# A change to a kernel

A Trainium2 kernel in raw Bass. Each change is traced through the code before it is run; then its result is given, and at the end why.

## The inputs

From the reference program:

~~~python
D_MODEL = 1024
BATCH = 1
SEQ = 256
DEPTH = 1
CHUNK = 64
Q_BLOCK = 128
POOL_WINDOWS = (2, 4, 8, 16)
N_POOL_GROUPS = len(POOL_WINDOWS)
POOL_WIDTH = D_MODEL // 2
POOL_GROUP = POOL_WIDTH // N_POOL_GROUPS
N_HEADS = 4
HEAD_DIM = D_MODEL // 16
V_HEAD_DIM = 2 * HEAD_DIM
QK_WIDTH = N_HEADS * 2 * HEAD_DIM
ATTN_WIDTH = N_HEADS * V_HEAD_DIM
ROT_DIM = HEAD_DIM // 4
ROPE_THETA = 500000.0
N_BRANCHES = 2
IN_WIDTH = POOL_WIDTH + 2 * QK_WIDTH + ATTN_WIDTH + N_BRANCHES * D_MODEL
N_EXPERTS = 32
TOP_K = 4
D_EXPERT = D_MODEL
SWIGLU_LIMIT = 7.0
SWIGLU_ALPHA = 1.702
NORM_EPS = 1e-6
kernel_name = "hybrid_pool_diffattn_moe_block"
_drawn_inputs = setup_inputs
def setup_inputs(seed: int = 0) -> dict:
    key = jax.random.key(seed)
    ks = jax.random.split(key, 26)
    f32 = jnp.float32
    nrm = lambda k, shape, sc: jax.random.normal(k, shape, f32) * sc
    L, D, E, F = DEPTH, D_MODEL, N_EXPERTS, D_EXPERT
    return {
        "x": nrm(ks[0], (BATCH, SEQ, D), 1.0),
        "mix_norm_g": 1.0 + nrm(ks[1], (L, D), 0.05),
        "w_in": nrm(ks[2], (L, D, IN_WIDTH), D ** -0.5),
        "b_branch_gate": nrm(ks[3], (L, N_BRANCHES * D), 0.02),
        "pool_w": nrm(ks[4], (L, N_POOL_GROUPS, POOL_GROUP, POOL_GROUP), POOL_GROUP ** -0.5),
        "pool_scale": 1.0 + nrm(ks[5], (L, POOL_WIDTH), 0.1),
        "pool_up": nrm(ks[6], (L, POOL_WIDTH, D), POOL_WIDTH ** -0.5),
        "q_norm_g": 1.0 + nrm(ks[7], (L, HEAD_DIM), 0.05),
        "k_norm_g": 1.0 + nrm(ks[8], (L, HEAD_DIM), 0.05),
        "lambda_q1": nrm(ks[9], (L, HEAD_DIM), 0.1),
        "lambda_k1": nrm(ks[10], (L, HEAD_DIM), 0.1),
        "lambda_q2": nrm(ks[11], (L, HEAD_DIM), 0.1),
        "lambda_k2": nrm(ks[12], (L, HEAD_DIM), 0.1),
        "subln_g": 1.0 + nrm(ks[13], (L, V_HEAD_DIM), 0.05),
        "attn_up": nrm(ks[14], (L, ATTN_WIDTH, D), ATTN_WIDTH ** -0.5),
        "w_out": nrm(ks[15], (L, D, D), D ** -0.5),
        "ffn_norm_g": 1.0 + nrm(ks[16], (L, D), 0.05),
        "router_w": nrm(ks[17], (L, D, E), D ** -0.5),
        "router_b": nrm(ks[18], (L, E), 0.01),
        "exp_w_gate": nrm(ks[19], (L, E, D, F), D ** -0.5),
        "exp_b_gate": nrm(ks[20], (L, E, F), 0.02),
        "exp_w_up": nrm(ks[21], (L, E, D, F), D ** -0.5),
        "exp_b_up": nrm(ks[22], (L, E, F), 0.02),
        "exp_w_down": nrm(ks[23], (L, E, F, D), F ** -0.5),
        "exp_b_down": nrm(ks[24], (L, E, D), 0.02),
    }
def setup_inputs(seed=0):
    import zlib
    import numpy as np
    out = dict(_drawn_inputs(seed))
    spreads = {}
    factors = {'b_branch_gate': 3.16,
     'lambda_k1': 5.419,
     'exp_b_gate': 7.054,
     'exp_b_up': 8.0,
     'exp_b_down': 6.691}
    for name, (base, spread) in spreads.items():
        noise = np.random.default_rng([zlib.crc32(name.encode()), seed]).standard_normal(out[name].shape)
        drawn = base * np.exp(spread * noise) if base else spread * noise
        out[name] = __import__('jax').numpy.asarray(drawn.astype(out[name].dtype))
    for name, factor in factors.items():
        out[name] = (out[name] * factor).astype(out[name].dtype)
    return out
~~~

## The kernel

This version passes the check below. Parts that the changes do not touch are left out, as marked.

~~~python
from contextlib import ExitStack
import numpy as np
import concourse.bass as bass
from concourse import mybir
ALU = mybir.AluOpType
ACT = mybir.ActivationFunctionType
AX = mybir.AxisListType
F32 = mybir.dt.float32
F32R = mybir.dt.float32r
BF16 = mybir.dt.bfloat16
I32 = mybir.dt.int32
U32 = mybir.dt.uint32
P = 128
D = 1024
S = 256
NT = S // P
NC = D // P
HEADS, HD, VD = 4, 64, 128
QK = HEADS * 2 * HD
POOLW = 512
NG = 4
PAD = 16
CHUNK = 64
ROT = HD // 4
# ... lines 25 to 27 left out
EPS = 1e-6
LIMIT, ALPHA = 7.0, 1.702
LAM_INIT = 0.8 - 0.6
MASKED = -1e30
HALF = 512
SLOTS = 8
PIECE = NC * HALF
BLOCK = 64
ROUNDS = S // BLOCK
UNROLL = 4
STEPS = E // UNROLL
# ... lines 39 to 45 stand in the diff
    c[:, C_TRI:C_TRI + P] = np.triu(np.ones((P, P)))
    c[:, C_ONES:C_ONES + P] = 1.0
    c[:, C_IOTA:C_IOTA + BLOCK] = np.arange(BLOCK)
    c[:, C_MINUS] = -((np.arange(P) // E) % 2)
    for g in range(NG):
        c[:, C_INV + 16 * g:C_INV + 16 * (g + 1)] = 1.0 / np.minimum(np.arange(1, 17), 2 << g)
    inv = (np.float32(500000.0) ** (-np.arange(0, ROT, 2, dtype=np.float32) / np.float32(ROT))).astype(np.float32)
    ang = np.arange(S, dtype=np.float32)[:, None] * inv[None, :]
    for t in range(NT):
# ... lines 55 to 57 left out
def build(nc, A, consts, out):
    with ExitStack() as ctx:
        def sb(name, shape, dt=F32):
            return ctx.enter_context(nc.sbuf_tensor(name, shape, dt))
        def sem(name):
            return ctx.enter_context(nc.semaphore(name))
        ps = ctx.enter_context(nc.psum_tensor("ps", [P, 8, HALF], F32))
        with ExitStack() as same_place:
            ring_r = [same_place.enter_context(nc.sbuf_tensor(f"ring_r{k}", [P, PIECE], F32R)) for k in range(SLOTS)]
        ring = sb("ring", [P, SLOTS, PIECE])
        xt = sb("xt", [P, NT, D])
        qk_tok = xt[:].rearrange("p t (w c) -> p w t c", w=2)
        con = sb("con", [P, C_WIDTH])
        cols = sb("cols", [P, R_ROWS])
        gain = sb("gain", [P, 2, 4])
        small = sb("small", [P, 256])
        with nc.sbuf_tensor("arena_r", [P, ARENA], F32R) as arena_r:
            pass
        arena = sb("arena", [P, ARENA])
# ... lines 77 to 82 stand in the diff
            at = taken[0]
            taken[0] += n
            assert taken[0] <= ARENA, taken[0]
            return arena[:, at:at + n]
        places = {}
        hT = part(NC * S).rearrange("p (c s) -> p c s", c=NC)
        places["q"] = taken[0]
        qT = part(HEADS * S).rearrange("p (h s) -> p h s", h=HEADS)
        places["k"] = taken[0]
        kT = part(HEADS * S).rearrange("p (h s) -> p h s", h=HEADS)
        places["gate"] = taken[0]
        gate = part(2 * NC * S).rearrange("p (c s) -> p c s", c=2 * NC)
        vtok = part(NT * 512).rearrange("p (t c) -> p t c", t=NT)
        places["u"] = taken[0]
        uT = part(NG * (S + PAD)).rearrange("p (g s) -> p g s", g=NG)
        places["p"] = taken[0]
        pT = part(NG * S).rearrange("p (g s) -> p g s", g=NG)
        sums = part(2 * (S + PAD)).rearrange("p (b s) -> p b s", b=2)
        prob = part(2 * 2 * S).rearrange("p (b m s) -> p b m s", b=2, m=2)
        diff = part(2 * S).rearrange("p (b s) -> p b s", b=2)
        diffT = part(2 * S).rearrange("p (b s) -> p b s", b=2)
        otok_flat = part(NT * 512)
        otok = otok_flat.rearrange("p (t c) -> p t c", t=NT)
        def pair(hi, lo, chunks):
            return tuple(arena_r[:, a:a + chunks * S].rearrange("p (c s) -> p c s", c=chunks) for a in (hi, lo))
        o_split = pair(places["q"], places["k"], HEADS)
        y_split = pair(places["u"], places["p"], NG)
        m_split = pair(places["gate"], places["gate"] + NC * S, NC)
# ... lines 111 to 116 stand in the diff
        gk = part(HD)
        poolw = part(NG * P).rearrange("p (g d) -> p g d", g=NG)
        rw = part(NC * E).rearrange("p (c e) -> p c e", c=NC)
        rb = part(E)
        h2 = hT.rearrange("p c s -> p (c s)").rearrange("p (t d) -> p t d", t=NT)
        taken[0] = NC * S
        x2T = part(NC * S).rearrange("p (c s) -> p c s", c=NC)
        h_in = part(2 * NC * BLOCK).rearrange("p (b c h s) -> p b c h s", b=2, c=4, h=2)
# ... lines 125 to 132 left out
        pickT = part(S)
# ... lines 134 to 167 left out
        ss = small[:, 0:2]
        rstd = small[:, 2:4]
        qss = small[:, 8:40].rearrange("p (i g) -> p i g", i=4)
        qrs = small[:, 40:72].rearrange("p (i g) -> p i g", i=4)
        lam2 = small[:, 136:138]
        neglam = small[:, 138:139]
        mx = small[:, 140:144].rearrange("p (b m) -> p b m", b=2)
        den = small[:, 200:216].rearrange("p (u m) -> p u m", m=2)
        rden = small[:, 216:224]
# ... lines 177 to 182 stand in the diff
        subln8 = small[:, 184:185]
        psum4 = small[:, 188:190]
        ss2 = small[:, 196:200].rearrange("p (t h) -> p t h", t=NT)
        cnt = small[0:1, 192:193]
        cnt2 = small[0:1, 194:196]
        ropeb = sb("ropeb", [P, 8, 16])
        params = ([(gq, A["q_norm_g"][0:1, :].broadcast_to([P, HD])), (gk, A["k_norm_g"][0:1, :].broadcast_to([P, HD]))]
                  + [(lamv[:, i, :], A[n][0:1, :].broadcast_to([P, HD]))
                     for i, n in enumerate(("lambda_q1", "lambda_q2", "lambda_k1", "lambda_k2"))]
                  + [(poolw, A["pool_w"][0].rearrange("g c d -> c g d")),
                     (rw, A["router_w"][0].rearrange("(c p) e -> p c e", p=P)),
                     (rb, A["router_b"][0:1, :].broadcast_to([P, E]))])
        rows = [(R_MIXG, A["mix_norm_g"].rearrange("l (c p) -> (l c) p", p=P)),
                (R_BGATE, A["b_branch_gate"].rearrange("l (c p) -> (l c) p", p=P)),
                (R_PSCALE, A["pool_scale"].rearrange("l (c p) -> (l c) p", p=P)),
                (R_SUBLN, A["subln_g"]),
                (R_FFNG, A["ffn_norm_g"].rearrange("l (c p) -> (l c) p", p=P))]
        PARAMS = len(params)
        slot_in = [sem(f"slot_in{i}") for i in range(SLOTS)]
        piece_done = sem("piece_done")
        zero_col = sem("zero_col")
        x_in = [sem(f"x_in{t}") for t in range(NT)]
# ... lines 205 to 210 stand in the diff
        dve_step = sem("dve_step")
        pool_step = sem("pool_step")
        cols_T = sem("cols_T")
        cols_ready = sem("cols_ready")
# ... lines 215 to 221 stand in the diff
        h_lo = sem("h_lo")
        w_hi = sem("w_hi")
        w_lo = sem("w_lo")
        y_hi = sem("y_hi")
        strip_done = sem("strip_done")
        strip_free = [sem("strip_free0"), sem("strip_free1")]
        qk_var = sem("qk_var")
        qk_std = sem("qk_std")
# ... lines 230 to 293 left out
        w_in = A["w_in"][0].rearrange("(c p) n -> p c n", p=P)
        w_out = A["w_out"][0].rearrange("(c p) n -> p c n", p=P)
# ... lines 296 to 299 left out
        front = ([w_in[:, :, 512 + 512 * i:1024 + 512 * i] for i in range(3)] + [w_in[:, :, 0:512]]
                 + [w_in[:, :, 2048 + 512 * i:2560 + 512 * i] for i in range(2)]
                 + [whole(A["pool_up"][0])]
                 + [w_in[:, :, 3072 + 512 * i:3584 + 512 * i] for i in range(2)]
                 + [whole(A["attn_up"][0])] + [cut(w_out, 0), cut(w_out, 1)])
        Q_P, K_P, V_P, U_P, GA_P, PUP_P, GB_P, AUP_P, WO_P = 0, 1, 2, 3, 4, 6, 7, 9, 10
        FRONT = len(front)
# ... lines 307 to 309 left out
        LAND, HIS, H_SLOT = 4, 3, 7
        SPLIT = [K_P, V_P, U_P, GA_P, GA_P + 1, PUP_P, GB_P, GB_P + 1, AUP_P, WO_P, WO_P + 1]
        def hi_slot(n):
            return LAND + SPLIT.index(n) % HIS
        GB1, WO1 = GB_P + 1, WO_P + 1
        ORDER = [GB1 % LAND, H_SLOT, AUP_P % LAND, hi_slot(AUP_P), WO_P % LAND, hi_slot(WO_P), WO1 % LAND, hi_slot(WO1)]
        LEFT_BY = [GB1, GB1, AUP_P, AUP_P, WO_P, WO_P, WO1, WO1]
        assert sorted(ORDER) == list(range(SLOTS))
        BEFORE = [len([n for n in range(FRONT) if n % LAND == k]) for k in ORDER]
        def as_chunks(ap, wide):
            return ap.rearrange("p (c n) -> p c n", c=4 if wide else NC)
        def front_slot(n, wide=False):
            return as_chunks(ring[:, n % LAND, :], wide)
        def split_piece(n):
            return ring_r[hi_slot(n)][:], ring_r[n % LAND][:]
        def split_slot(n, wide=False):
            return tuple(as_chunks(ap, wide) for ap in split_piece(n))
        def slot(n):
            return as_chunks(ring[:, ORDER[n % SLOTS], :], True)
        h_split = tuple(ring_r[H_SLOT][:, NC * S * i:NC * S * (i + 1)].rearrange("p (c s) -> p c s", c=NC)
# ... lines 330 to 337 left out
        strips = ([("qkv", i) for i in range(6)] + [("u", g) for g in range(NG)]
                  + [("gate", c) for c in range(NC - 1)] + [("group", i) for i in range(2)] + [("gate", NC - 1)]
                  + [("pup", c) for c in range(NC)] + [("gate", NC + c) for c in range(NC)]
# ... lines 341 to 349 left out
            eng.wait_ge(strip_free[strip_no[s] % 2], strip_no[s] // 2 + 1)
        def front_piece_free(eng, n):
            last = {Q_P: ("qkv", 1), K_P: ("qkv", 3), V_P: ("qkv", 5), U_P: ("u", 3), GA_P: ("gate", 3),
                    GA_P + 1: ("gate", 7), PUP_P: ("pup", NC - 1), GB_P: ("gate", 11), GB_P + 1: ("gate", 15),
                    AUP_P: ("aup", NC - 1)}
            if n in last:
                strip_wait(eng, last[n])
            else:
# ... lines 358 to 369 stand in the diff
                    front_piece_free(sp, n - LAND)
                sp.dma_start(front_slot(n, wide=src.shape[1] == 4), src).then_inc(slot_in[n % LAND], 16)
                if n == PUP_P + LAND:
                    for k, name in enumerate(("exp_b_gate", "exp_b_up", "exp_b_down")):
                        for row in range(4):
                            half = row // 2
                            sp.dma_start(bias_raw[E * row:E * (row + 1), k, :],
                                         A[name][0][:, HALF * half:HALF * (half + 1)]).then_inc(bias_in, 16)
                if n == GB_P + 1:
                    sp.wait_ge(qk_T, 4)
                    for t in range(NT):
                        sp.dma_start(xt[:, t, :], A["x"][0, P * t:P * (t + 1), :]).then_inc(x_again, 16)
            def expert_pieces(step, at, first=False):
                for j in range(UNROLL):
                    for m, name in enumerate(("exp_w_gate", "exp_w_up", "exp_w_down")):
                        w = A[name][0].rearrange("e (h p c) n -> p e h (c n)", h=2, p=P)
                        for half in range(2):
                            n = PIECES_PER_EXPERT * j + 2 * m + half
                            if first and n < SLOTS:
                                front_piece_free(sp, LEFT_BY[n])
                            else:
                                sp.wait_ge(piece_done, at * (UNROLL * PIECES_PER_EXPERT) + (n - SLOTS + 1))
                            src = w[:, bass.ds(step * UNROLL + j, 1), half:half + 1, :]
                            src = src.rearrange("p e h n -> p (e h n)")
                            sp.dma_start(ring[:, ORDER[n % SLOTS], :], src).then_inc(slot_in[ORDER[n % SLOTS]], 16)
            expert_pieces(0, 0, first=True)
            with sp.Fori(1, STEPS) as step:
                expert_pieces(step, step)
            sp.wait_ge(rounds_ready, 1)
            rounds = sp.value_load(rounds_i[0:1, 0:1], min_val=1, max_val=ROUNDS)
            with sp.If(rounds > 1):
                with sp.Fori(1, rounds) as r:
                    with sp.Fori(0, STEPS) as step:
                        expert_pieces(step, r * STEPS + step)
            for t in range(NT):
                for half in range(2):
                    part_cols = slice(HALF * half, HALF * (half + 1))
                    sp.wait_ge(out_ready, 2 * t + half + 1)
                    sp.dma_start(out[0, P * t:P * (t + 1), part_cols], xt[:, t, part_cols]).then_inc(out_done, 16)
            sp.wait_ge(out_done, 16 * 2 * NT)
        @block.tensor
        def _(pe):
            mm, tr = nc.tensor.matmul, nc.tensor.transpose
            ALL = slice(None)
            def piece_wait(n):
                pe.wait_ge(slot_in[n % LAND], 16 * (n // LAND + 1))
# ... lines 416 to 418 left out
            def mm3(dst, a, b, start, stop):
                mm(dst, a[0], b[1], start=start, stop=False)
                mm(dst, a[1], b[0], start=False, stop=False)
                return mm(dst, a[0], b[0], start=False, stop=stop)
            def both(ops, *at):
                return tuple(ap[at] for ap in ops)
            def strip_start(s):
                n = strip_no[s]
# ... lines 427 to 455 stand in the diff
                        if t == 0 and c % 2 == 0:
                            split_wait(piece, c // 2)
                        last = mm3(strip_bank(s), both(h_split, ALL, c, tokens), both(split_slot(piece), ALL, c),
                                   start=(c == 0), stop=(c == NC - 1))
                    last.then_inc(strip_done, 1)
            for w in range(2):
                pe.wait_ge(qk_ready, NT * (w + 1))
                for t in range(NT):
                    for h in range(HEADS):
                        last = tr(ps[:, 4 + 2 * w + t, P * h:P * (h + 1)], qk_tok[:, w, t, P * h:P * (h + 1)], ident)
                    last.then_inc(qk_T, 1)
            def by_channel(s, piece, cc):
                strip_start(s)
                columns = slice(P * cc, P * (cc + 1))
                dst = strip_bank(s)[:, 0:S]
                for c in range(NC):
                    if cc == 0 and c % 2 == 0:
                        split_wait(piece, c // 2)
                    last = mm3(dst, both(split_slot(piece), ALL, c, columns), both(h_split, ALL, c),
# ... lines 475 to 478 left out
            def gate_strip(c):
                by_channel(("gate", c), (GA_P if c < NC else GB_P) + (c % NC) // 4, c % 4)
            def group_maps():
                pe.wait_ge(par_in, 16 * PARAMS)
                pe.wait_ge(pooled, NG)
                for i in range(2):
                    s = ("group", i)
                    strip_start(s)
                    for g in range(2):
                        last = mm(strip_bank(s)[:, S * g:S * (g + 1)], poolw[:, 2 * i + g, :], pT[:, 2 * i + g, :],
# ... lines 489 to 493 left out
            for step in range(STEPS_ATT):
                if step < len(units):
# ... lines 496 to 503 left out
                    for m in range(2):
                        b = 4 + 2 * (step % 2) + m
                        rows = slice(HD * m, HD * (m + 1))
                        mm(ps[:, b, 0:keys], qT[rows, h, P * t:P * (t + 1)], kT[rows, h, 0:keys],
                           start=True, stop=True)
                    for m in range(2):
                        b = 4 + 2 * (step % 2) + m
                        last = mm(ps[:, b, keys - CHUNK:keys], mask_q[:], mask_k[:],
# ... lines 512 to 516 left out
                if 1 <= step <= len(units):
# ... lines 518 to 521 left out
                    for kc in range(t + 1):
                        last = tr(ps[:, 2, P * kc:P * (kc + 1)], diff[:, (step - 1) % 2, P * kc:P * (kc + 1)], ident)
                    last.then_inc(diff_T, 1)
                if step >= 2:
# ... lines 526 to 532 left out
                    for kc in range(t + 1):
                        last = mm(ps[:, 3, VD * h:VD * (h + 1)], diffT[:, step % 2, P * kc:P * (kc + 1)],
                                  vtok[:, kc, VD * h:VD * (h + 1)], start=(kc == 0), stop=(kc == t))
                    last.then_inc(o_done, 1)
            def up(kind, piece, src):
                for m in range(NC):
                    strip_start((kind, m))
                    for k in range(4):
                        if m == 0:
                            split_wait(piece, k)
# ... lines 543 to 600 left out
            for b in range(4):
                mm(ps[:, b, :], zrow[:, 0:P], zrow[:], start=True, stop=True)
            pe.wait_ge(chosen_ready, 1)
            mm(ps[:, 5, 0:E], tri, chosen[:, 0, :], start=True, stop=True)
            mm(ps[:, 5, E:2 * E], ones, chosen[:, 0, :], start=True, stop=False)
            mm(ps[:, 5, E:2 * E], tri, chosen[:, 1, :], start=False, stop=True).then_inc(rank_done, 1)
            for t in range(NT):
                last = mm(ps[0:1, 7, 0:E], ones[:, 0:1], chosen[:, t, :], start=(t == 0), stop=(t == NT - 1))
            last.then_inc(rank_done, 1)
            def gather(buf):
                for t in range(NT):
                    for half in range(2):
                        last = mm(ps[BLOCK * half:BLOCK * (half + 1), 6, :], pick[:, buf, t, :],
                                  h2[:, t, HALF * half:HALF * (half + 1)], start=(t == 0), stop=(t == NT - 1))
                last.then_inc(gathered, 1)
            def turn(bank, src):
                for c in range(4):
                    last = tr(ps[:, bank, P * c:P * (c + 1)], src[:, P * c:P * (c + 1)], ident)
                return last
            def scatter(signal=None):
                for t in range(NT):
                    for half in range(2):
                        rows = slice(BLOCK * half, BLOCK * (half + 1))
                        last = mm(ps[:, 2 * t + half, :], pickT[rows, P * t:P * (t + 1)], y_e[rows, :],
# ... lines 625 to 636 left out
            with pe.Fori(0, rounds) as r:
                with pe.Fori(0, STEPS) as step:
                    done = (r * STEPS + step) * UNROLL
                    landed = (r * STEPS + step) * (16 * UNROLL * PIECES_PER_EXPERT // SLOTS)
                    for j in range(UNROLL):
                        buf = j % 2
                        def product(k, bank, src):
                            n = PIECES_PER_EXPERT * j + k
                            pe.wait_ge(slot_in[ORDER[n % SLOTS]], landed + 16 * (BEFORE[n % SLOTS] + n // SLOTS + 1))
                            for c in range(4):
                                for half in range(2):
                                    last = mm(ps[BLOCK * half:BLOCK * (half + 1), bank, :], src[:, c, k % 2, :],
# ... lines 649 to 651 left out
                        def biases(k, bank):
                            mm(ps[:, bank, :], this_e[:, buf].rearrange("p h s -> p (h s)"), bias_rows[:, k, :],
# ... lines 654 to 668 left out
                        for t in range(NT):
                            last = tr(ps[:, 5, P * t:P * (t + 1)], pickw[:, buf, t].rearrange("p h s -> p (h s)"), ident)
# ... lines 671 to 673 left out
                        pe.wait_ge(actT_ready, done + (j + 1))
                        biases(2, 7)
                        product(4, 7, actT)
                        product(5, 7, actT)
            pe.wait_ge(pickT_ready, rounds * E + 1)
            pe.wait_ge(y_ready, rounds * E + 1)
            scatter(signal=scattered)
        @block.scalar
# ... lines 682 to 696 stand in the diff
                    act.wait_ge(slot_in[n % LAND], 16 * (n // LAND + 1))
                    if k >= HIS:
                        front_piece_free(act, SPLIT[k - HIS])
                hi, _lo = split_piece(n)
                nc.scalar.copy(quarter(hi, q), quarter(ring[:, n % LAND, :], q)).then_inc(w_hi, 1)
            def hi_parts(n):
                for q in range(PARTS):
# ... lines 704 to 712 stand in the diff
                if i == 2:
                    hi_parts(V_P)
                s = ("qkv", i)
                strip_wait(act, s)
                if t == 0 and w == 0:
                    act.wait_ge(h_T, 4)
                nc.scalar.copy(qk_tok[:, w, t, :], strip_bank(s))
                if i >= 2:
                    act.wait_ge(qk_var, i - 1)
                strip_release(fn(squares[:, i % 2, :], strip_bank(s), ACT.Square), s)
                act.wait_ge(qk_var, i + 1)
                fn(qrs[:, i, :], qrs[:, i, :], ACT.Sqrt).then_inc(qk_std, 1)
            hi_parts(U_P)
            for t in range(NT):
                s = ("qkv", 4 + t)
                strip_wait(act, s)
                strip_release(nc.scalar.copy(vtok[:, t, :], strip_bank(s)), s)
# ... lines 730 to 732 left out
            fn(lam2, lam2, ACT.Exp).then_inc(lam_exp, 1)
            for t in range(NT):
                act.wait_ge(qk_T, t + 1)
                nc.scalar.copy(qT[:, :, P * t:P * (t + 1)],
                               ps[:, 4 + t, :].rearrange("p (h s) -> p h s", h=HEADS)).then_inc(q_moved, 1)
            def u_copy(g):
                s = ("u", g)
                strip_wait(act, s)
                strip_release(nc.scalar.copy(uT[:, g, PAD:], strip_bank(s)[:, 0:S]), s)
            def gate_tanh(c):
                s = ("gate", c)
                strip_wait(act, s)
                strip_release(fn(gate[:, c, :], strip_bank(s)[:, 0:S], ACT.Tanh, bias=hgate[:, c:c + 1], scale=0.5), s)
            def group_hi():
                for i in range(2):
                    s = ("group", i)
                    strip_wait(act, s)
                    if i == 0:
                        act.wait_ge(pooled, NG)
                    for g in range(2):
                        last = fn(y_split[0][:, 2 * i + g, :], strip_bank(s)[:, S * g:S * (g + 1)], ACT.Copy,
                                  scale=phalf[:, 2 * i + g:2 * i + g + 1])
# ... lines 755 to 760 left out
            def head_squares(t):
                act.wait_ge(o_done, HEADS * (t + 1))
                if t == 0:
                    nc.scalar.copy(otok[:, t, :], ps[:, 3, :])
                fn(junk[:, t, 0:HALF], ps[:, 3, :], ACT.Square).then_inc(o_ready, 1)
            for step in range(STEPS_ATT):
                b = step % 2
                if step < len(units):
# ... lines 769 to 771 left out
                    for m in range(2):
                        fn(prob[:, b, m, 0:keys], ps[:, 4 + 2 * b + m, 0:keys], ACT.Exp, bias=mx[:, b, m:m + 1],
# ... lines 774 to 777 left out
                if 1 <= step <= len(units):
                    t, h = units[step - 1]
                    act.wait_ge(diff_T, step)
                    nc.scalar.copy(diffT[:, (step - 1) % 2, 0:P * (t + 1)], ps[:, 2, 0:P * (t + 1)]).then_inc(diffT_ready, 1)
# ... lines 782 to 788 left out
            fn(ors, ors, ACT.Sqrt).then_inc(o_std, 1)
# ... lines 790 to 793 left out
            for t in range(NT):
                act.wait_ge(o_T, t + 1)
                fn(o_split[0][:, :, P * t:P * (t + 1)], ps[:, 2 + t, :].rearrange("p (h s) -> p h s", h=HEADS), ACT.Copy,
                   scale=subln8).then_inc(o_hi, 1)
# ... lines 798 to 801 left out
            for m in range(NC):
                act.wait_ge(merged, m + 1)
                nc.scalar.copy(m_split[0][:, m, :], gate[:, NC + m, :]).then_inc(m_hi, 1)
            act.wait_ge(bias_in, 16 * 12)
            nc.scalar.copy(bias_rows, bias_raw).then_inc(bias_hi, 1)
            def squares2(t, half):
# ... lines 808 to 810 left out
                fn(junk2[t], xt[:, t, HALF * half:HALF * (half + 1)], ACT.Square,
                   accum_out=ss2[:, t, half:half + 1]).then_inc(x2_sq, 1)
            def root2(t):
                act.wait_ge(x2_var, t + 1)
                act.wait_ge(x2_sq, wo_count(t, 1))
                fn(rstd[:, t:t + 1], ss2[:, t, 1:2], ACT.Sqrt, scale=1.0 / D, bias=ss[:, t:t + 1]).then_inc(x2_std, 1)
# ... lines 817 to 821 left out
            nc.scalar.copy(x2T[:, 4:8, 0:P], ps[:, 1, :].rearrange("p (c s) -> p c s", c=4)).then_inc(x2T_odd, 1)
# ... lines 823 to 825 left out
            fn(topw[:], topw[:], ACT.Exp).then_inc(top_exp, 1)
            act.wait_ge(gathered, 1)
            nc.scalar.copy(h_got, ps[:, 6, :]).then_inc(hg_ready, 1)
            act.wait_ge(rounds_ready, 1)
            rounds = act.value_load(rounds_i[0:1, 0:1], min_val=1, max_val=ROUNDS)
            with act.Fori(0, rounds) as r:
                with act.Fori(0, STEPS) as step:
                    done = (r * STEPS + step) * UNROLL
                    for j in range(UNROLL):
                        act.wait_ge(g_ready, done + (j + 1))
                        fn(sig, g1, ACT.Sigmoid, scale=ALPHA).then_inc(sig_ready, 1)
                        act.wait_ge(gathered, done + (j + 2))
                        nc.scalar.copy(h_got, ps[:, 6, :]).then_inc(hg_ready, 1)
                        act.wait_ge(act_T, done + (j + 1))
                        nc.scalar.copy(actT.rearrange("p c h s -> p (c h s)"), ps[:, 7, :]).then_inc(actT_ready, 1)
                        act.wait_ge(pick_T, done + (j + 1))
                        nc.scalar.copy(pickT, ps[:, 5, 0:S]).then_inc(pickT_ready, 1)
                        act.wait_ge(piece_done, done * PIECES_PER_EXPERT + (PIECES_PER_EXPERT * j + 6))
                        nc.scalar.copy(y_e, ps[:, 7, :]).then_inc(y_ready, 1)
        @block.gpsimd
        def _(pool):
            steps = [0]
            def own(ins):
                steps[0] += 1
                ins.then_inc(pool_step, 1)
                pool.wait_ge(pool_step, steps[0])
            gp = nc.gpsimd
            own(gp.memset(uT[:, :, 0:PAD], 0.0))
# ... lines 854 to 860 left out
            for g in range(NG):
                strip_read(pool, ("u", g))
                cur = uT[:, g, :]
                for k in range(g + 1):
                    lo, shift = (2 << k) - 1, 1 << k
                    nxt = sums[:, k % 2, :]
                    own(gp.tensor_tensor(nxt[:, lo:], cur[:, lo:], cur[:, lo - shift:S + PAD - shift], ALU.add))
                    cur = nxt
                gp.tensor_scalar(pT[:, g, 16:], cur[:, PAD + 16:], 1.0 / (2 << g), None, ALU.mult)
                own(gp.tensor_tensor(pT[:, g, 0:16], cur[:, PAD:PAD + 16], con[:, C_INV + 16 * g:C_INV + 16 * g + 16],
                                     ALU.mult))
                gp.tensor_tensor(pT[:, g, :], pT[:, g, :], uT[:, g, PAD:], ALU.subtract).then_inc(pooled, 1)
            for m in range(NC):
                pool.wait_ge(m_hi, m + 1)
                gp.tensor_tensor(m_split[1][:, m, :], gate[:, NC + m, :], m_split[0][:, m, :].bitcast(F32),
# ... lines 876 to 880 left out
        @block.vector
        def _(dve):
            v = nc.vector
            steps = [0]
            def own(ins):
                steps[0] += 1
                ins.then_inc(dve_step, 1)
                dve.wait_ge(dve_step, steps[0])
# ... lines 889 to 914 stand in the diff
                dve.wait_ge(w_hi, PARTS * SPLIT.index(n) + q + 1)
                hi, lo = split_piece(n)
                minus(quarter(lo, q), quarter(ring[:, n % LAND, :], q), quarter(hi, q)).then_inc(w_lo, 1)
            def lo_parts(n):
                for q in range(PARTS):
                    lo_part(n, q)
            for t in range(NT):
# ... lines 922 to 928 stand in the diff
            own(v.tensor_tensor(lamv[:, 0:2, :], lamv[:, 0:2, :], lamv[:, 2:4, :], ALU.mult))
            v.tensor_reduce(lam2, lamv[:, 0:2, :], AX.X, ALU.add).then_inc(lam_sum, 1)
            for i in range(4):
                w, t = divmod(i, NT)
                if i == 2:
# ... lines 934 to 940 stand in the diff
                own(v.tensor_tensor(z, z, wide(qrs[:, i, :], [P, 8, HD], 2), ALU.mult))
                own(v.tensor_tensor(z, z, wide((gq, gk)[w], [P, 8, HD], 1), ALU.mult))
                cosb = wide(con[:, C_COS + 8 * t:C_COS + 8 * t + 8], [P, 8, 8], 1)
                sinb = wide(con[:, C_SIN + 8 * t:C_SIN + 8 * t + 8], [P, 8, 8], 1)
                v.tensor_tensor(ropeb[:, :, 0:8], z[:, :, 8:16], sinb, ALU.mult)
                own(v.tensor_tensor(ropeb[:, :, 8:16], z[:, :, 0:8], sinb, ALU.mult))
                v.tensor_tensor(z[:, :, 0:8], z[:, :, 0:8], cosb, ALU.mult)
                own(v.tensor_tensor(z[:, :, 8:16], z[:, :, 8:16], cosb, ALU.mult))
                own(v.tensor_tensor(z[:, :, 0:8], z[:, :, 0:8], ropeb[:, :, 0:8], ALU.subtract))
                v.tensor_tensor(z[:, :, 8:16], z[:, :, 8:16], ropeb[:, :, 8:16], ALU.add).then_inc(qk_ready, 1)
# ... lines 951 to 956 left out
            own(v.tensor_tensor(neglam, lam2[:, 1:2], lam2[:, 0:1], ALU.subtract))
            own(v.tensor_scalar(neglam, neglam, -LAM_INIT, None, ALU.add))
            def head_sums(t):
                dve.wait_ge(o_ready, t + 1)
                return v.tensor_reduce(oss[:, HEADS * t:HEADS * (t + 1)],
                                       junk[:, t, 0:HALF].rearrange("p (h d) -> p h d", h=HEADS), AX.X, ALU.add)
# ... lines 963 to 966 left out
            for step in range(len(units)):
# ... lines 968 to 973 left out
                own(v.reciprocal(rden[:, step:step + 1], den[:, step, 1:2]))
                own(v.scalar_tensor_tensor(out=ratio[:, step:step + 1], in0=den[:, step, 0:1], scalar=neglam,
                                           in1=rden[:, step:step + 1], op0=ALU.mult, op1=ALU.mult))
                v.scalar_tensor_tensor(out=diff[:, b, 0:keys], in0=prob[:, b, 1, 0:keys], scalar=ratio[:, step:step + 1],
                                       in1=prob[:, b, 0, 0:keys], op0=ALU.mult, op1=ALU.add).then_inc(diff_ready, 1)
# ... lines 979 to 981 left out
            v.scalar_tensor_tensor(out=oeps, in0=den[:, :, 0], scalar=EPS, in1=den[:, :, 0], op0=ALU.mult, op1=ALU.mult)
            for i in range(2):
                s = ("group", i)
                dve.wait_ge(y_hi, i + 1)
                for g in range(2):
                    k = 2 * i + g
                    last = v.scalar_tensor_tensor(out=y_split[1][:, k, :], in0=strip_bank(s)[:, S * g:S * (g + 1)],
                                                  scalar=phalf[:, k:k + 1],
                                                  in1=y_split[0][:, k, :].bitcast(F32), op0=ALU.mult, op1=ALU.subtract)
                strip_release(last, s)
            lo_part(GB_P, 1)
            own(head_sums(1))
            v.scalar_tensor_tensor(out=ors, in0=oss, scalar=1.0 / VD, in1=oeps, op0=ALU.mult, op1=ALU.add).then_inc(o_var, 1)
            def head_norms():
                dve.wait_ge(o_std, 1)
                own(v.reciprocal(ors, ors))
                for t in range(NT):
                    z = otok[:, t, :].rearrange("p (h d) -> p h d", h=HEADS)
                    full = ps[:, 3, :].rearrange("p (h d) -> p h d", h=HEADS) if t else z
                    v.tensor_tensor(z, full, wide(ors[:, HEADS * t:HEADS * (t + 1)], [P, HEADS, VD], 2),
                                    ALU.mult).then_inc(o_normed, 1)
            for m in range(NC):
                s = ("pup", m)
                strip_wait(dve, s)
                strip_read(dve, ("gate", m))
                strip_release(v.scalar_tensor_tensor(out=gate[:, m, :], in0=gate[:, m, :], scalar=1.0,
                                                     in1=strip_bank(s)[:, 0:S], op0=ALU.add, op1=ALU.mult), s)
# ... lines 1009 to 1014 left out
            for t in range(NT):
                dve.wait_ge(o_hi, t + 1)
                part_t = (slice(None), slice(None), slice(P * t, P * (t + 1)))
                v.scalar_tensor_tensor(out=o_split[1][part_t], in0=ps[:, 2 + t, :].rearrange("p (h s) -> p h s", h=HEADS),
                                       scalar=subln8, in1=o_split[0][part_t].bitcast(F32), op0=ALU.mult,
                                       op1=ALU.subtract).then_inc(o_lo, 1)
            lo_parts(WO_P)
            for m in range(NC):
                s = ("aup", m)
                strip_wait(dve, s)
                strip_read(dve, ("gate", NC + m))
                strip_release(v.scalar_tensor_tensor(out=gate[:, NC + m, :], in0=gate[:, NC + m, :], scalar=1.0,
                                                     in1=strip_bank(s)[:, 0:S], op0=ALU.add, op1=ALU.mult), s)
                strip_read(dve, s)
                v.tensor_tensor(gate[:, NC + m, :], gate[:, m, :], gate[:, NC + m, :], ALU.add).then_inc(merged, 1)
            lo_parts(WO_P + 1)
            dve.wait_ge(bias_hi, 1)
            v.scalar_tensor_tensor(out=bias_rows, in0=bias_rows.bitcast(F32), scalar=con[:, C_MINUS:C_MINUS + 1],
                                   in1=bias_raw, op0=ALU.mult, op1=ALU.add).then_inc(bias_ready, 1)
            by_row = ident.rearrange("p (h q e) -> p h q e", h=2, q=2)
            v.tensor_tensor(of_expert, by_row[:, :, 0, :], by_row[:, :, 1, :], ALU.add)
            v.tensor_tensor(rw, rw, wide(cols[:, R_FFNG:R_FFNG + NC], [P, NC, E], 2), ALU.mult).then_inc(rw_ready, 1)
            dve.wait_ge(x_again, 16 * NT)
            def residual(t, half):
                dve.wait_ge(wo_done, wo_count(t, half))
                z = xt[:, t, HALF * half:HALF * (half + 1)]
                v.tensor_tensor(z, z, ps[:, 4 + 2 * t + half, :], ALU.add).then_inc(x2_ready, 1)
            def first_half(t):
                dve.wait_ge(x2_sq, wo_count(t, 0))
                v.tensor_scalar(ss[:, t:t + 1], ss2[:, t, 0:1], 1.0 / D, EPS, ALU.mult, ALU.add).then_inc(x2_var, 1)
# ... lines 1045 to 1050 left out
            def normed(t):
                for half in range(2):
                    part_cols = slice(HALF * half, HALF * (half + 1))
                    v.tensor_scalar(h2[:, t, part_cols].rearrange("q (c p) -> q p c", c=4),
                                    xt[:, t, part_cols].rearrange("q (p c) -> q p c", c=4), rstd[:, t:t + 1], None,
                                    ALU.mult).then_inc(h2_ready, 1)
# ... lines 1057 to 1065 left out
            v.tensor_copy(x2T[:, 4:8, P:S], ps[:, 3, :].rearrange("p (c s) -> p c s", c=4)).then_inc(x2T_last, 1)
# ... lines 1067 to 1085 left out
            v.tensor_reduce(chosen, eq4.rearrange("p t k e -> p t e k"), AX.X, ALU.add).then_inc(chosen_ready, 1)
# ... lines 1087 to 1100 left out
            def name_expert(e, buf):
                v.tensor_copy(this_e[:, buf], of_expert[:, :, bass.ds(e, 1)].broadcast_to([P, 2, BLOCK])).then_inc(pick_ready, 1)
# ... lines 1103 to 1112 left out
            v.scalar_tensor_tensor(out=rounds_i[:], in0=cnt, scalar=3.0 * BLOCK, in1=cnt2[:, 1:2],
                                   op0=ALU.is_gt, op1=ALU.add).then_inc(rounds_ready, 1)
# ... lines 1115 to 1125 left out
            def gathered_in(buf):
                v.tensor_tensor(h_in[:, buf], ps[:, 6, :].rearrange("p (c h s) -> p c h s", c=4, h=2),
                                wide(gain[:].rearrange("p h c -> p c h"), [P, 4, 2, BLOCK], 3),
                                ALU.mult).then_inc(h_in_ready, 1)
# ... lines 1130 to 1134 left out
            with dve.Fori(0, rounds) as r:
                with dve.Fori(0, STEPS) as step:
                    done = (r * STEPS + step) * UNROLL
                    after = ((step + 1) & (STEPS - 1)) * UNROLL
                    for j in range(UNROLL):
# ... lines 1140 to 1146 left out
                        v.tensor_tensor(gs, g1, sig, ALU.mult).then_inc(expert_step, 1)
# ... lines 1148 to 1150 left out
                        v.scalar_tensor_tensor(out=act_out.rearrange("q (c p) -> q p c", c=4),
                                               in0=u1.rearrange("q (p c) -> q p c", c=4), scalar=1.0,
                                               in1=gs.rearrange("q (p c) -> q p c", c=4), op0=ALU.add,
                                               op1=ALU.mult).then_inc(act_ready, 1)
                        dve.wait_ge(h_turned, done + (j + 2))
                        gathered_in(1 - j % 2)
            for t in range(NT):
                for half in range(2):
                    dve.wait_ge(scattered, 2 * t + half + 1)
                    z = xt[:, t, HALF * half:HALF * (half + 1)]
                    v.tensor_tensor(z, z, ps[:, 2 * t + half, :], ALU.add).then_inc(out_ready, 1)
# ... lines 1162 to 1179 left out
~~~

## The check

Each version is built for the chip and then run in the instruction-level simulator with its race detector on. The run must end, and the outputs must be finite and agree with the reference within bounds. A version can fail by a data race, a semaphore race, a deadlock, NaN or inf, wrong values, a read of memory that it has not written, or a refusal by the build. The simulator fills memory that was never written with NaN and refuses most reads of bytes that still belong to an earlier tile.

## Change 1, to the kernel above

~~~diff
--- before.py
+++ after.py
@@ -39,7 +39,7 @@
 PIECES_PER_EXPERT = 6
 ARENA = 16400
 C_IDENT, C_TRI, C_ONES, C_IOTA, C_INV, C_COS, C_SIN, C_MINUS, C_WIDTH = 0, 128, 256, 384, 448, 512, 528, 544, 545
-R_MIXG, R_BGATE, R_PSCALE, R_SUBLN, R_FFNG, R_ROWS = 0, 8, 24, 28, 29, 37
+R_MIXG, R_BGATE, R_PSCALE, R_SUBLN, R_FFNG, R_ROWS = 0, 32, 48, 52, 53, 61
 def shape_constants():
     c = np.zeros((P, C_WIDTH), np.float32)
     c[:, C_IDENT:C_IDENT + P] = np.eye(P)
@@ -77,6 +77,7 @@
         ident = con[:, C_IDENT:C_IDENT + P]
         tri = con[:, C_TRI:C_TRI + P]
         ones = con[:, C_ONES:C_ONES + P]
+        ones_f = ones
         iota = con[:, C_IOTA:C_IOTA + BLOCK]
         taken = [0]
         def part(n):
@@ -111,6 +112,8 @@
         prow = otok_flat[:, 0:P]
         lamv = otok_flat[:, P:P + 4 * HD].rearrange("p (i d) -> p i d", i=4)
         squares = prob.rearrange("p b m s -> p b (m s)")
+        h_normed = gate[:, 0:NC, :]
+        diag = sums.rearrange("p b s -> p (b s)")[:, 0:NT * P].rearrange("p (t s) -> p t s", t=NT)
         junk = gate[:, NC:, :].rearrange("p (t c) s -> p t (c s)", t=NT)
         first_end = taken[0]
         gq = part(HD)
@@ -177,6 +180,8 @@
         ratio = small[:, 224:232]
         oeps = small[:, 232:240]
         phalf = small[:, 240:244]
+        var = small[:, 244:246]
+        qeps = small[:, 246:248]
         oss = small[:, 152:160]
         ors = small[:, 160:168]
         hgate = small[:, 168:184]
@@ -205,6 +210,12 @@
         x_again = sem("x_again")
         con_in = sem("con_in")
         rows_in = sem("rows_in")
+        mix_in = sem("mix_in")
+        q_in = [sem(f"q_in{q}") for q in range(3)]
+        mix_ready = sem("mix_ready")
+        diag_ready = sem("diag_ready")
+        spread = sem("spread")
+        normed_T = sem("normed_T")
         gain_in = sem("gain_in")
         par_in = sem("par_in")
         out_done = sem("out_done")
@@ -215,7 +226,6 @@
         x_sq = sem("x_sq")
         x_var = sem("x_var")
         x_std = sem("x_std")
-        h_ready = sem("h_ready")
         h_T = sem("h_T")
         hT_ready = sem("hT_ready")
         h_hi = sem("h_hi")
@@ -358,12 +368,17 @@
                 eng.wait_ge(wo_done, wo_count(1, n - WO_P))
         @block.sync
         def _(sp):
-            for t in range(NT):
-                sp.dma_start(xt[:, t, :], A["x"][0, P * t:P * (t + 1), :]).then_inc(x_in[t], 16)
-            for r0, src in rows:
-                sp.dma_start(prow[r0:r0 + src.shape[0], :], src).then_inc(rows_in, 16)
+            sp.dma_start(xt[:, 0, :], A["x"][0, 0:P, :]).then_inc(x_in[0], 16)
+            r0, src = rows[0]
+            sp.dma_start(prow[r0:r0 + src.shape[0], :], src).then_inc(mix_in, 16)
+            sp.dma_start(xt[:, 1, :], A["x"][0, P:S, :]).then_inc(x_in[1], 16)
+            for q in range(3):
+                sp.dma_start(front_slot(Q_P)[:, 2 * q:2 * q + 2, :], front[Q_P][:, 2 * q:2 * q + 2, :]).then_inc(q_in[q], 16)
+            sp.dma_start(front_slot(Q_P)[:, 6:8, :], front[Q_P][:, 6:8, :]).then_inc(slot_in[Q_P % LAND], 16)
             for n, src in enumerate(front):
-                if n == 1:
+                if n == Q_P:
+                    continue
+                if n == V_P:
                     for dst, par in params:
                         sp.dma_start(dst, par).then_inc(par_in, 16)
                 if n >= LAND:
@@ -427,29 +442,43 @@
                 if n >= 2:
                     pe.wait_ge(strip_free[n % 2], n // 2)
             pe.wait_ge(con_in, 16)
-            pe.wait_ge(rows_in, 16 * 5)
-            tr(ps[:, 0, 0:R_ROWS], prow[0:R_ROWS, :], ident[0:R_ROWS, 0:R_ROWS]).then_inc(cols_T, 1)
-            for t in range(NT):
-                pe.wait_ge(h_ready, t + 1)
+            pe.wait_ge(mix_in, 16)
+            tr(ps[:, 6, 0:NC], prow[0:NC, :], ident[0:NC, 0:NC]).then_inc(cols_T, 1)
+            for t in range(NT):
+                pe.wait_ge(x_in[t], 16)
                 for q in range(2):
                     for c in range(4):
                         last = tr(ps[:, 2 + 2 * t + q, P * c:P * (c + 1)],
                                   xt[:, t, P * (4 * q + c):P * (4 * q + c + 1)], ident)
                     last.then_inc(h_T, 1)
-            pe.wait_ge(cols_ready, 1)
+            pe.wait_ge(rows_in, 16 * 4)
+            tr(ps[:, 1, R_BGATE:R_ROWS], prow[R_BGATE:R_ROWS, :],
+               ident[R_BGATE:R_ROWS, R_BGATE:R_ROWS]).then_inc(cols_T, 1)
+            def q_wait(q):
+                if q < 3:
+                    pe.wait_ge(q_in[q], 16)
+                else:
+                    piece_wait(Q_P)
             for i, piece in enumerate((Q_P, K_P, V_P)):
                 for t in range(NT):
                     s = ("qkv", 2 * i + t)
                     strip_start(s)
                     tokens = slice(P * t, P * (t + 1))
-                    if piece == Q_P:
-                        piece_wait(piece)
-                        pe.wait_ge(hT_ready, 2 * t + 2)
+                    if piece == Q_P and t == 1:
+                        pe.wait_ge(cols_ready, 1)
+                        pe.wait_ge(diag_ready, NT)
+                        for k in range(NT):
+                            last = mm(ps[:, 7, P * k:P * (k + 1)], ones_f, diag[:, k, :], start=True, stop=True)
+                        last.then_inc(spread, 1)
                     elif piece == K_P and t == 0:
                         pe.wait_ge(h_hi, 4)
                         pe.wait_ge(h_lo, 4)
                     for c in range(NC):
                         if piece == Q_P:
+                            if c % 4 == 0:
+                                pe.wait_ge(hT_ready, 2 * t + c // 4 + 1)
+                            if t == 0 and c % 2 == 0:
+                                q_wait(c // 2)
                             last = mm(strip_bank(s), hT[:, c, tokens], front_slot(piece)[:, c, :],
                                       start=(c == 0), stop=(c == NC - 1))
                             continue
@@ -682,15 +711,16 @@
         def _(act):
             fn = nc.scalar.activation
             act.dma_start(con[:], consts).then_inc(con_in, 16)
+            for r0, src in rows[1:]:
+                act.dma_start(prow[r0:r0 + src.shape[0], :], src).then_inc(rows_in, 16)
             act.dma_start(gain[:], A["ffn_norm_g"].rearrange("l (h p c) -> p (l h) c", h=2, p=P)).then_inc(gain_in, 16)
             act.wait_ge(zero_col, 1)
             fn(scrap[:, 1:2], scrap[:, 0:1], ACT.Sqrt)
             for t in range(NT):
                 act.wait_ge(x_in[t], 16)
                 fn(junk[:, t, :], xt[:, t, :], ACT.Square, accum_out=ss[:, t:t + 1]).then_inc(x_sq, 1)
-            for t in range(NT):
                 act.wait_ge(x_var, t + 1)
-                fn(rstd[:, t:t + 1], rstd[:, t:t + 1], ACT.Sqrt).then_inc(x_std, 1)
+                fn(rstd[:, t:t + 1], var[:, t:t + 1], ACT.Sqrt).then_inc(x_std, 1)
             def hi_part(n, q):
                 k = SPLIT.index(n)
                 if q == 0:
@@ -704,9 +734,9 @@
                     hi_part(n, q)
             for t in range(NT):
                 for q in range(2):
-                    act.wait_ge(hT_ready, 2 * t + q + 1)
+                    act.wait_ge(normed_T, 2 * t + q + 1)
                     place = (slice(None), slice(4 * q, 4 * q + 4), slice(P * t, P * (t + 1)))
-                    nc.scalar.copy(h_split[0][place], hT[place]).then_inc(h_hi, 1)
+                    nc.scalar.copy(h_split[0][place], h_normed[place]).then_inc(h_hi, 1)
             hi_parts(K_P)
             for i in range(4):
                 w, t = divmod(i, NT)
@@ -889,26 +919,37 @@
             def wide(col, shape, axis):
                 return col.unsqueeze(axis).broadcast_to(shape)
             v.memset(scrap[:, 0:1], 1.0).then_inc(zero_col, 1)
+            dve.wait_ge(cols_T, 1)
+            v.tensor_copy(cols[:, 0:NC], ps[:, 6, 0:NC]).then_inc(mix_ready, 1)
+            dve.wait_ge(mix_ready, 1)
             for t in range(NT):
                 dve.wait_ge(x_sq, t + 1)
-                v.tensor_scalar(rstd[:, t:t + 1], ss[:, t:t + 1], 1.0 / D, EPS, ALU.mult, ALU.add).then_inc(x_var, 1)
-            for t in range(NT):
-                dve.wait_ge(x_std, t + 1)
-                own(v.reciprocal(rstd[:, t:t + 1], rstd[:, t:t + 1]))
-                v.tensor_scalar(xt[:, t, :], xt[:, t, :], rstd[:, t:t + 1], None, ALU.mult).then_inc(h_ready, 1)
-            dve.wait_ge(cols_T, 1)
-            v.tensor_copy(cols[:], ps[:, 0, 0:R_ROWS]).then_inc(cols_ready, 1)
-            dve.wait_ge(cols_ready, 1)
-            v.tensor_scalar(hgate, cols[:, R_BGATE:R_BGATE + 2 * NC], 0.5, None, ALU.mult)
-            v.tensor_scalar(phalf, cols[:, R_PSCALE:R_PSCALE + NG], 0.5, None, ALU.mult)
-            own(v.tensor_scalar(subln8, cols[:, R_SUBLN:R_SUBLN + 1], 0.5 * (1.0 - LAM_INIT), None, ALU.mult))
-            for t in range(NT):
+                v.tensor_scalar(var[:, t:t + 1], ss[:, t:t + 1], 1.0 / D, EPS, ALU.mult, ALU.add).then_inc(x_var, 1)
                 for q in range(2):
                     dve.wait_ge(h_T, 2 * t + q + 1)
                     v.tensor_tensor(hT[:, 4 * q:4 * q + 4, P * t:P * (t + 1)],
                                     ps[:, 2 + 2 * t + q, :].rearrange("p (c s) -> p c s", c=4),
                                     wide(cols[:, R_MIXG + 4 * q:R_MIXG + 4 * q + 4], [P, 4, P], 2),
                                     ALU.mult).then_inc(hT_ready, 1)
+            dve.wait_ge(x_std, NT)
+            own(v.reciprocal(rstd, rstd))
+            for t in range(NT):
+                v.tensor_scalar(diag[:, t, :], ident, rstd[:, t:t + 1], None, ALU.mult).then_inc(diag_ready, 1)
+            dve.wait_ge(x_var, NT)
+            own(v.tensor_scalar(qeps, var, EPS, None, ALU.mult))
+            dve.wait_ge(cols_T, 2)
+            v.tensor_copy(cols[:, R_BGATE:], ps[:, 1, R_BGATE:R_ROWS]).then_inc(cols_ready, 1)
+            dve.wait_ge(cols_ready, 1)
+            v.tensor_scalar(hgate, cols[:, R_BGATE:R_BGATE + 2 * NC], 0.5, None, ALU.mult)
+            v.tensor_scalar(phalf, cols[:, R_PSCALE:R_PSCALE + NG], 0.5, None, ALU.mult)
+            own(v.tensor_scalar(subln8, cols[:, R_SUBLN:R_SUBLN + 1], 0.5 * (1.0 - LAM_INIT), None, ALU.mult))
+            dve.wait_ge(hT_ready, 2 * NT)
+            dve.wait_ge(spread, 1)
+            for t in range(NT):
+                for q in range(2):
+                    place = (slice(None), slice(4 * q, 4 * q + 4), slice(P * t, P * (t + 1)))
+                    v.tensor_tensor(h_normed[place], hT[place], wide(ps[:, 7, P * t:P * (t + 1)], [P, 4, P], 1),
+                                    ALU.mult).then_inc(normed_T, 1)
             def minus(dst, whole_ap, hi):
                 return v.tensor_tensor(dst, whole_ap, hi.bitcast(F32), ALU.subtract)
             def lo_part(n, q):
@@ -922,7 +963,7 @@
                 for q in range(2):
                     dve.wait_ge(h_hi, 2 * t + q + 1)
                     place = (slice(None), slice(4 * q, 4 * q + 4), slice(P * t, P * (t + 1)))
-                    minus(h_split[1][place], hT[place], h_split[0][place]).then_inc(h_lo, 1)
+                    minus(h_split[1][place], h_normed[place], h_split[0][place]).then_inc(h_lo, 1)
             lo_parts(K_P)
             dve.wait_ge(par_in, 16 * PARAMS)
             v.tensor_scalar(gq, gq, HD ** -0.5, None, ALU.mult)
@@ -934,7 +975,12 @@
                     lo_parts(V_P)
                 strip_read(dve, ("qkv", i))
                 own(v.tensor_reduce(qss[:, i, :], squares[:, i % 2, :].rearrange("p (g d) -> p g d", d=HD), AX.X, ALU.add))
-                v.tensor_scalar(qrs[:, i, :], qss[:, i, :], 1.0 / HD, EPS, ALU.mult, ALU.add).then_inc(qk_var, 1)
+                if w == 0:
+                    v.scalar_tensor_tensor(out=qrs[:, i, :], in0=qss[:, i, :], scalar=1.0 / HD,
+                                           in1=qeps[:, t:t + 1].broadcast_to([P, 8]), op0=ALU.mult,
+                                           op1=ALU.add).then_inc(qk_var, 1)
+                else:
+                    v.tensor_scalar(qrs[:, i, :], qss[:, i, :], 1.0 / HD, EPS, ALU.mult, ALU.add).then_inc(qk_var, 1)
                 dve.wait_ge(qk_std, i + 1)
                 own(v.reciprocal(qrs[:, i, :], qrs[:, i, :]))
                 z = qk_tok[:, w, t, :].rearrange("p (g d) -> p g d", d=HD)
~~~

### Trace

1. Hunks in order.
   - Row constants: mix gains stay at rows 0:8; the rest move to 32:61, and `R_ROWS` becomes 61.
   - `ones_f` names `ones`. `h_normed` covers `gate[:, 0:8]`; `diag` covers the first 256 columns of `sums`.
   - `var` and `qeps` take `small` 244:248.
   - Semaphores `mix_in`, `q_in`, `mix_ready`, `diag_ready`, `spread`, `normed_T` are added; `h_ready` is removed.
   - SP: x and mix rows interleave, Q is cut into four DMAs, and params move before V_P.
   - PE: the mix transpose goes to bank 6, the other rows to bank 1, raw x to banks 2 to 5, and a spread product to bank 7.
   - ACT issues four row DMAs, reads `var`, and copies high parts from `h_normed`.
   - DVE scales raw x by gain, builds `diag`, `qeps` and `h_normed`, and changes the Q variance.

2. Row layout. The lengths after mix are 16, 4, 1 and 8: rows 32:48, 48:52, 52:53 and 53:61. Every row of `prow[R_BGATE:R_ROWS]` is written, 29 in all. Rows 8:32 stay unwritten; does anything read them? The transposes take `prow[0:NC]` and `prow[32:61]`, and the copies fill `cols[:, 0:8]` and `cols[:, 32:61]`. The printed readers start at R_MIXG (8 columns), R_BGATE, R_PSCALE, R_SUBLN and R_FFNG. The hole at 8:32 is untouched.

3. Is the second transpose legal? Its data and its identity both start at partition 32 and span 29 rows, within one 32-row strip. The TensorE page of the Trainium skill allows starts at 0/32/64/96 and requires the row tile to match the operand start. Output is `ps[:, 1, 32:61]`, 128 partitions by 29 fp32 columns. The identity block `ident[32:61, 32:61]` is a 29-wide eye. Different row tiles of one tiling mode must not write one bank and quadrant together: neighbours write banks 4 and 5 before and bank 0 after, so no bank is shared.

4. Row semaphores. `rows[0]` adds 16 to `mix_in`; PE waits 16. `rows[1:]` holds four entries, making 64; PE waits `16 * 4`. `cols_T` reaches 1, then 2, both from PE in order. DVE waits 1 before reading bank 6 and 2 before reading bank 1.

5. Does the (qkv, 1) strip overwrite bank 1 before DVE copies it? `strip_start` has no wait for n below 2. The body of `strip_bank` is left out, so the strip may be in bank 1. In the t == 1 branch, `pe.wait_ge(cols_ready, 1)` precedes every product, and `cols_ready` is raised by the copy itself. Bank 0 no longer carries columns, so strip 0 meets no reader there.

6. Q loading. q = 0, 1, 2 use separate semaphores at 16 each; the last pair of chunks raises `slot_in[0]` to 16, and `piece_wait(0)` asks 16. At strip 0, c = 0, 2, 4, 6 wait on the four in turn; strip 1 runs after them on PE. The enumerate loop skips n = 0, so piece 4 brings `slot_in[0]` to 32, after `front_piece_free(sp, 0)` waits on strip (qkv, 1). The completion counts cannot mix.

7. Statistics loop. t = 0: ACT Square raises `x_sq` to 1; DVE writes `var[:, 0]` and raises `x_var` to 1; ACT takes the root into `rstd[:, 0]`. DVE then waits `h_T` 1 and 2, which PE gives after `x_in[0]`. t = 1 repeats with 2, 2, and `h_T` 3 and 4. Neither engine waits on a later action of the other. DVE waits `x_std` 2 before the reciprocal, with `own` after it, so the [P,1] scalar in `diag` is not the stale read that the VectorE page warns of. `qeps` waits `x_var` 2 and is itself under `own`.

8. Does `diag` read an ordered `ident`? DVE has no `con_in` wait, but it passed `cols_T >= 1`, and PE issued that transpose after its `con_in` wait. The order holds through PE.

9. Could the spread deadlock? PE strip 0 needs `hT_ready` 1 and 2, then strip 1 needs `cols_ready` 1 and `diag_ready` 2. DVE has all four hT writes, diag, qeps and the column copy before its own `wait_ge(spread, 1)`. The second row transpose precedes strip 0 on PE. ACT is held at `normed_T` 1 before emptying any strip, yet strips 0 and 1 need no release. K_P does, and by then ACT proceeds. The chain ends.

10. Values of the spread. The sum over p of ones[p, i] * diag[p, j] gives rstd_k[j] on every row i, so bank 7 holds the token factor along the free axis, as hT's token axis needs. The k = 1 product with `start=True` clears bits only; k = 0 columns keep their data and nothing accumulates. The broadcast is [P,128] to [P,1,128] to [P,4,128], with one PSUM input, which is legal for VectorE.

11. Q without normalising: raw q equals true q divided by rstd. The division now uses sqrt(mean(raw²) + EPS*var), and var = 1/rstd². Multiplying top and bottom by rstd gives the reference expression. The branch `w == 0` covers i = 0, 1, with `t` selecting qeps 0 and 1. K, V and the others use `h_split`, built from `h_normed`, hence normalised.

12. Borrowed memory. `junk` is gate chunks 8:16, apart from `h_normed` in 0:8. Does tanh overwrite `h_normed` while DVE still subtracts? The gate strips follow K_P's `pe.wait_ge(h_lo, 4)`, and ACT waits on the strip. `diag` is read by PE before `spread`; Pool writes `sums` only after `strip_read(pool, ("u", g))`, later on PE. Pool's lines 854 to 860 are left out and not judged.

13. `qk_tok` aliases `xt`. ACT's first copy waits `h_T` 4, so all x transposes are finished; its own Squares raised `x_sq`, which DVE waited on before `normed_T`. DVE no longer reads or writes xt there. Banks 4 to 7 are transposed into again only after `qk_ready` 2 or 4, raised by DVE after its reads of hT inputs, bank 6 and bank 7.

14. `hgate` readers on ACT: the hgate write precedes `own(subln8)` on DVE, which precedes `normed_T`, which ACT awaits. `h_lo` waits `h_hi`, itself behind `normed_T`, so the read of `h_normed` is ordered. For `small` 244:248, the printed neighbour `phalf` ends at 244; names in left-out lines cannot be seen. No printed wait on `h_ready` remains.

15. Weighing. No fault was found among races, counts, cycles, legality or algebra. The riskiest new access is strip 1 over the bank 1 columns, closed by `pe.wait_ge(cols_ready, 1)`; next is the row-32 transpose, supported by the start-partition rule. The forecast is a pass, with residual risk in left-out lines.

Verdict before the run: it passes the check (chance of passing: 84 in 100).

### Result

The version passed the check. It also gave the right result on a Trainium2 chip.

## Why change 1 passed

A near version failed with a data race:

~~~text
PsumBankConflict: PSUM bank conflict (core 0): PE WRITE(ps) and the earlier PE WRITE(ps) both use PSUM bank 6, partitions 0-31, and nothing orders them: the earlier instruction is PE instruction #1 and engine PE is only synchronized with PE instructions through #0. PSUM collision: two Tensor Engine matmuls from different row tiles (stationary operands at SBUF partitions 0 and 32, tiling mode 32x128) write the same PSUM bank quadrant (partitions 0-127 and 0-127) without ordering. The PE array runs different row tiles of one tiling mode concurrently; on trn2 this is NRT error 1004 (PSUM_COLLISION) at 4 or more fp32 columns per matmul and silently wrong sums at 1-2 columns.
[cut]
~~~

From that version to this one:

~~~diff
--- before.py
+++ after.py
@@ -453,5 +453,5 @@
                     last.then_inc(h_T, 1)
             pe.wait_ge(rows_in, 16 * 4)
-            tr(ps[:, 6, R_BGATE:R_ROWS], prow[R_BGATE:R_ROWS, :],
+            tr(ps[:, 1, R_BGATE:R_ROWS], prow[R_BGATE:R_ROWS, :],
                ident[R_BGATE:R_ROWS, R_BGATE:R_ROWS]).then_inc(cols_T, 1)
             def q_wait(q):
@@ -466,4 +466,5 @@
                     tokens = slice(P * t, P * (t + 1))
                     if piece == Q_P and t == 1:
+                        pe.wait_ge(cols_ready, 1)
                         pe.wait_ge(diag_ready, NT)
                         for k in range(NT):
@@ -938,5 +939,5 @@
             own(v.tensor_scalar(qeps, var, EPS, None, ALU.mult))
             dve.wait_ge(cols_T, 2)
-            v.tensor_copy(cols[:, R_BGATE:], ps[:, 6, R_BGATE:R_ROWS]).then_inc(cols_ready, 1)
+            v.tensor_copy(cols[:, R_BGATE:], ps[:, 1, R_BGATE:R_ROWS]).then_inc(cols_ready, 1)
             dve.wait_ge(cols_ready, 1)
             v.tensor_scalar(hgate, cols[:, R_BGATE:R_BGATE + 2 * NC], 0.5, None, ALU.mult)
~~~

The weakest place is the pair of small transposes. `prow[0:NC, :]` starts at partition 0 and `prow[R_BGATE:R_ROWS, :]` at partition 32, so they use different row tiles of one tiling mode. The TensorE and PSUM pages of the Trainium skill say such tiles run concurrently and must not write one bank and quadrant together; the message states the same rule. Here the first writes `ps[:, 6, 0:NC]` and the second `ps[:, 1, R_BGATE:R_ROWS]`, so the banks differ.

The near version wrote both to bank 6, in columns 0:8 and 32:61. Disjoint columns gave no protection. The message names PE instruction #1 as the earlier write, likely the mix transpose, and stationary operands at partitions 0 and 32. The x transposes issued between them carry no ordering the checker accepts: PE was synchronized only through #0.

Bank 1 then needs protection of its own. A later strip may use it (`strip_bank` is left out), and strip ("qkv", 1) has no release wait. `pe.wait_ge(cols_ready, 1)` makes PE wait for DVE's copy out of bank 1, which itself followed `dve.wait_ge(cols_T, 2)`. A version with bank 1 but without that wait is not run.

The trace in hindsight. The forecast was right. Steps 3 and 5 decided it. Step 3 named the row-tile rule but tested it only on neighbours, banks 4 and 5 before and bank 0 after; it never compared the mix transpose in bank 6, the pair the near version broke. The same neighbour test would have let bank 6 through. Steps 3 and 5 rest partly on the left-out `strip_bank`; step 12 leaves Pool's hidden lines open, and step 14 the hidden names in `small`. The result settles these doubts for this version: no race or overlap was reported, and the chip gave the right result.

To carry over. When one transpose is split into smaller ones that start at different 32-partition strips, compare the PSUM bank of every pair of row tiles, not only of adjacent instructions, and find the wait that frees each newly chosen bank.
